# A change to a kernel

A Trainium2 kernel in raw Bass. Each change is traced through the code before it is run; then its result is given, and at the end why.

## The inputs

From the reference program:

~~~python
D_MODEL = 1024
BATCH = 1
SEQ = 512
DEPTH = 2
GRID_W = 64
CTX_LEN = 256
FOUR_GROUPS = 4
FOUR_GC = D_MODEL // 8
FOUR_WIDTH = FOUR_GROUPS * FOUR_GC
NA_HEADS = 8
NA_HEAD_DIM = D_MODEL // 16
NA_WIDTH = NA_HEADS * NA_HEAD_DIM
NA_WIN_ROWS = 8
NA_WIN_COLS = 16
POOL_SIZES = (2, 4, 8, 16)
POOL_GC = D_MODEL // len(POOL_SIZES)
MLP_HIDDEN = 4 * D_MODEL
N_MOD = 6
RMS_EPS = 1e-6
N_EVEN = (DEPTH + 1) // 2
N_ODD = DEPTH // 2
DEPTH_2 = 1
ATTN_HEAD_DIM = 64
ATTN_Q_HEADS = 16
ATTN_KV_HEADS = 2
ATTN_GROUP = ATTN_Q_HEADS // ATTN_KV_HEADS
ATTN_WIDTH = ATTN_Q_HEADS * ATTN_HEAD_DIM
ATTN_KV_WIDTH = ATTN_KV_HEADS * ATTN_HEAD_DIM
WINDOW = 128
ATTN_BLOCK = 128
HGRN_EXPAND = 128
HGRN_HEADS = D_MODEL // HGRN_EXPAND
HGRN_K = HGRN_EXPAND
HGRN_V = D_MODEL // HGRN_HEADS
HGRN_KEY_WIDTH = HGRN_HEADS * HGRN_K
HGRN_WIDTH = HGRN_HEADS * HGRN_V
CHUNK = 64
FFN_HIDDEN = -(-(8 * D_MODEL) // (3 * 256)) * 256
EPS = 1e-6
NEG_INF = -1e30
IN_WIDTH = sum(IN_SPLITS)
def setup_inputs(seed=0):
    out = dict(first_inputs(seed))
    for name, value in second_inputs(seed + 1).items():
        if name != "x":
            out[name + "_2"] = value
    return out
def setup_inputs(seed=0):
    import zlib
    import numpy as np
    out = dict(_drawn_inputs(seed))
    spreads = {}
    factors = {'norm1_g': 5.946,
     'q_norm_g': 8.0,
     'k_norm_g': 8.0,
     'rpb': 8.0,
     'norm_mix_g_2': 4.952,
     'b_in_2': 8.0,
     'attn_sinks_2': 58.927,
     'hgrn_lb_logits_2': 8.0,
     'hgrn_norm_g_2': 8.0,
     'norm_ffn_g_2': 3.247}
    for name, (base, spread) in spreads.items():
        noise = np.random.default_rng([zlib.crc32(name.encode()), seed]).standard_normal(out[name].shape)
        drawn = base * np.exp(spread * noise) if base else spread * noise
        out[name] = __import__('jax').numpy.asarray(drawn.astype(out[name].dtype))
    for name, factor in factors.items():
        out[name] = (out[name] * factor).astype(out[name].dtype)
    return out
~~~

## The kernel

This version passes the check below. Parts that the changes do not touch are left out, as marked.

~~~python
from contextlib import ExitStack
import numpy as np
import concourse.bass as bass
from concourse import mybir
F32 = mybir.dt.float32
F32R = mybir.dt.float32r
ALU = mybir.AluOpType
ACT = mybir.ActivationFunctionType
AX_X = mybir.AxisListType.X
P = 128
D = 1024
KC = D // P
S = 512
L = 256
BC = 256
# ... lines 16 to 26 left out
RAW = 4
PLAN = [("v", 2), ("k", 2), ("q", 2), ("f", 2), ("wout", 4), ("mlp0", 32), ("pool", 4), ("mlp1", 32),
        ("aq", 4), ("akv", 1), ("ga", 8), ("hgrn", 16), ("gb", 8), ("wout2", 4), ("ffn", 34)]
FIRST, _at = {}, 0
for _name, _n in PLAN:
    FIRST[_name] = _at
# ... lines 33 to 40 left out
MOD_EARLY, MOD_MID = 6, 10
C_ID, C_ONH, C_ONE, C_EPS, C_EPSQ, C_ONV, C_SEL, C_END = 0, 128, 256, 257, 258, 259, 387, 389
# ... lines 43 to 45 left out
def build_program(nc, t):
    es = ExitStack()
    with es:
# ... lines 49 to 55 left out
        uh = at("uh", [P, KC, S], F32R, o); o += 16 * KB
        ul = at("ul", [P, KC, S], F32R, o); o += 16 * KB
        sqx = at("sqx", [P, KC, S], F32, 32 * KB)
        mmid0 = at("mmid0", [P, 4, 2 * BC], F32, 24 * KB)
        mmid1 = at("mmid1", [P, 4, 2 * BC], F32, 40 * KB)
        raw = at("raw", [P, RAW, KC, BC], F32, o); o += 32 * KB
        wh = at("wh", [P, 2, KC, BC], F32R, o); o += 16 * KB
        wl = at("wl", [P, 2, KC, BC], F32R, o); o += 16 * KB
# ... lines 64 to 75 left out
        rc = at("rc", [P, 2, 4], F32, o); o += 32
        modf = at("modf", [P, 8, KC, BC], F32, A)
# ... lines 78 to 88 left out
        mraw = at("mraw", [P, 2, 4, 2 * BC], F32, A + 48 * KB)
# ... lines 90 to 107 left out
        acc = at("acc", [P, 2, 2 * BC], F32, A + 88 * KB)
# ... lines 109 to 118 left out
        zt = at("zt", [P, FG, 4, BC], F32, A + 16 * KB)
# ... lines 120 to 155 left out
        bank = [nc.alloc_psum_tensor(f"bank{i}", [P, S], F32) for i in range(8)]
        raw_full = [sem(f"raw_full{i}") for i in range(RAW)]
        split_hi, split_lo = sem("split_hi"), sem("split_lo")
# ... lines 159 to 211 left out
        ones_h = con[:, C_ONH:C_ONH + P]
        ones_v = con[:, C_ONV:C_ONV + P]
        sel = con[:, C_SEL:C_SEL + 2]
        one_col = con[:, C_ONE:C_ONE + 1]
        eps_col = con[:, C_EPS:C_EPS + 1]
        epsq_col = con[:, C_EPSQ:C_EPSQ + 1]
        def f32(x):
# ... lines 219 to 230 stand in the diff
            eng.wait_ge(bank_full[bank_of(b, 1)], used(b, q, per) + 1)
        HN = [("k", 0), ("k", 1), ("kc", 0), ("k", 2), ("k", 3), ("q", 0), ("q", 1), ("q", 2), ("q", 3), ("kc", 1)]
        HN_AFTER = {(3, -1): 0, (3, 0): 1, (3, 1): 2, (4, 0): 3, (4, 1): 4, (5, 0): 5, (5, 1): 6, (6, 0): 7, (6, 1): 8, (7, 0): 9}
        def hn_place(i):
            kind, m = HN[i]
            if kind == "kc":
                return bank[4 + m][:, :], ctx_free, kcT[:, 2 * m:2 * m + 2, :].rearrange("p a n -> p (a n)")
# ... lines 238 to 263 left out
        def mod_bank(p):
            return bank[0] if MOD_EARLY <= 2 * p < MOD_MID else bank[7]
        def mod_part(m):
            if MOD_EARLY <= m < MOD_MID:
# ... lines 268 to 297 left out
            return 0 <= n < HG_HEADS
        PAIRS = [(hp, w) for hp in range(4) for w in range(QT)]
        def by_column(x, lo, n):
            return x.rearrange("p (r c) -> p r c", c=COLS)[:, :, lo:lo + n]
        block = es.enter_context(nc.Block())
        @block.sync
# ... lines 304 to 311 stand in the diff
                    sp.wait_ge(mod0_full, 8)
                else:
                    mod_summed(sp, m - 2, q, per)
                if m == MOD_EARLY:
                    wait_block(sp, 7)
                sp.dma_start(mod_part(m), t["w_modr"][count(m, q, per)]).then_inc(mraw_full[m % 2], 16)
            sp.dma_start(craw[:], t["c_cols"]).then_inc(c_in, 16)
# ... lines 319 to 332 left out
            for b in range(8):
                if 4 <= b + 2 <= 8:
                    load(b + 2, t["w_in"][b + 2] if b < 6 else t["w_out"][0])
                if 2 * b < MOD_EARLY:
# ... lines 337 to 346 left out
                if b == 5:
# ... lines 348 to 350 left out
                    mod_summed(sp, MOD_EARLY - 1)
# ... lines 352 to 356 left out
            for m in range(MOD_EARLY, MOD_MID):
# ... lines 358 to 366 left out
            with sp.Fori(0, 4) as q:
                for j in range(8):
                    if j == 4:
                        sp.wait_ge(ccol_full, 1)
                    load(m0 + j, (t["w1_0"] if j < 4 else t["w2_0"])[4 * q + j % 4], q, 8)
                    if j >= 2:
                        load_mod(MOD0 + j - 2, q, 6)
# ... lines 374 to 380 stand in the diff
            with sp.Fori(0, 4) as q:
                for j in range(8):
                    load(b0 + j, (t["w1_1"] if j < 4 else t["w2_1"])[4 * q + j % 4], q, 8)
            b0 = FIRST["aq"]
            for j in range(5):
                load(b0 + j, t["w_att2"][j])
                if j == 3:
# ... lines 388 to 408 left out
            for j in range(10):
                load(b0 + 24 + j, t["w_gu"][16 + j] if j < 6 else t["w_dn"][8 + j - 6, :, 0:6, :], nk=KC if j < 6 else 6)
            for k in range(KC):
                sp.wait_ge(out_ready, k + 1)
                sp.dma_start(t["out"][:, k, :], fin[:, k, :]).then_inc(out_done, 16)
            sp.wait_ge(out_done, 16 * KC)
        @block.scalar
        def _(act):
            def split(b, q=0, per=0, part=None):
# ... lines 418 to 435 stand in the diff
                    h_wait(act, name, k)
                    if k >= 2:
                        act.wait_ge(sq_added, added(name) + max(k - 2, 1))
                    elif i:
                        act.wait_ge(sum_full, i)
                    act.activation(sq[:, k % 2, 0:n], src[:, k, :], ACT.Square).then_inc(sq_ready, 1)
# ... lines 442 to 452 left out
            def root(name, n=S):
                i = NORM[name]
                act.wait_ge(sum_full, i + 1)
                out, c = (rrow[:, 0, :], P) if name not in ("x", "ctx") else (rc[:, 0, 0:n // P], n // P)
                act.activation(out, norm_banks(name)[0][:, 0:c], ACT.Sqrt, bias=eps_col, scale=P / D).then_inc(root_ready, 1)
            def highs(name, shift, hi, n=S, beside=None, between=None):
                i = NORM[name]
                for k in range(KC):
                    if beside is not None and k in (2, 3):
                        split(beside, part=k - 2)
                    if between is not None and k == 6:
                        between()
                    if name in EARLY and k in (4, 5):
                        split(THIRD[name], part=k - 4)
                    act.wait_ge(t_ready, 8 * i + k + 1)
                    if shift is None:
                        ins = act.activation(hi[:, k, :], tt[:, k % 2, 0:n], ACT.Copy)
# ... lines 470 to 478 left out
            split(0)
            root("x")
            def rows_out(u):
                act.wait_ge(rows_full, u + 1)
                act.activation(modrow[:, u % 2, :], bank[4 + u % 2][:, 0:2 * P], ACT.Copy).then_inc(rows_copied, 1)
# ... lines 484 to 488 left out
            for k in range(KC):
                act.wait_ge(t_ready, k + 1)
                act.activation(uh[:, k, :], tt[:, k % 2, :], ACT.Identity, bias=mx[:, k, 0, 0:1]).then_inc(uhi_ready, 1)
                if k == 3:
                    split(1)
# ... lines 494 to 506 left out
            def hn_root(i):
# ... lines 508 to 510 left out
                if HN[i][0] == "q":
                    act.activation(tt[:, i % 2], bank[6][:], ACT.Sqrt, bias=epsq_col, scale=float(DH)).then_inc(hroot_ready, 1)
                else:
                    act.activation(tt[:, i % 2], bank[6][:], ACT.Sqrt, bias=eps_col).then_inc(hroot_ready, 1)
            for b in range(8):
                if b:
                    split(b + 1)
                if b in (1, 2):
                    act.wait_ge(ctx_full, b)
                    act.activation(vc[:, :, BC * (b - 1):BC * b], bank[3 + b][:].rearrange("p (a n) -> p a n", a=2), ACT.Copy).then_inc(ctx_free, 1)
# ... lines 521 to 523 left out
                for half in range(2):
# ... lines 525 to 531 left out
                    if b < 2:
                        act.wait_ge(bank_full[bi], used(b) + 1)
                        act.activation(vnat[:, 2 * half:2 * half + 2, BC * b:BC * b + BC],
                                       bank[bi][:].rearrange("p (a n) -> p a n", a=2), ACT.Copy).then_inc(bank_free[bi], 1)
                    if b >= 6:
# ... lines 537 to 539 left out
                        act.activation(fT[:, 2 * (b - 6) + half, :], bank[bi][:], ACT.Copy).then_inc(bank_free[bi], 1)
            def y_copy(g):
# ... lines 542 to 544 left out
                act.activation(ysb[:, g % 2], bank[6 + g % 2][:].rearrange("p (a n) -> p a n", a=4), ACT.Copy).then_inc(y_ready, 1)
            y_copy(0)
            for g in range(FG):
# ... lines 548 to 550 left out
                act.activation(uh[:, g, :], bank[4 + g % 2][:], ACT.Copy).then_inc(four_hi, 1)
# ... lines 552 to 557 left out
            def copy_pt(i):
                if i >= 2:
                    act.wait_ge(o_full, i - 1)
                for e in range(2):
                    act.wait_ge(pt_full, 2 * i + e + 1)
                    act.activation(pT[:, i % 2, e, :], bank[6 + e][:], ACT.Copy).then_inc(pt_copied, 1)
            def o_high(hp):
# ... lines 565 to 567 left out
                act.activation(uh[:, 4 + hp, :].rearrange("p (r w c) -> p w r c", r=ROWS, c=QC),
                               bank[2 + hp % 2][:].rearrange("p (w r c) -> p w r c", r=ROWS, c=QC), ACT.Copy).then_inc(o_hi, 1)
# ... lines 570 to 577 left out
            for b in range(8, 12):
                split(b + 1)
# ... lines 580 to 582 left out
            split(FIRST["mlp0"] + 1)
            statistics("mlp0", (7,))
            root("mlp0")
            def mlp(layer, after):
                b0 = FIRST[f"mlp{layer}"]
                def group(q, last=False, first=False):
                    for j in range(8):
                        for half in range(2 if j < 4 else 0):
                            bi, m = bank_of(b0 + j, half), 2 * j + half
                            if first and j == 0:
# ... lines 593 to 600 left out
                        if (not last or j < 7) and not (first and j == 0):
                            split(b0 + j + 2, q, 8)
                        if last and j >= 4:
                            if j < 7 or after not in EARLY:
                                statistics(after, (2 * (j - 4), 2 * (j - 4) + 1))
                            else:
                                statistics(after, (6,))
                                split(b0 + 33)
                                statistics(after, (7,))
                if layer == 0:
                    group(0, first=True)
                with act.Fori(1 - layer, 3) as q:
                    group(q)
                group(3, True)
# ... lines 615 to 620 stand in the diff
            def pool_out(g):
                for half in range(2):
# ... lines 623 to 629 stand in the diff
            for k in range(KC):
                h_wait(act, "mlp1", k)
                act.wait_ge(sum_full, NORM["mlp1"]) if k < 2 else act.wait_ge(sq_summed, k - 1)
                act.activation(sq[:, k % 2], h[:, k, :], ACT.Square).then_inc(sq_ready, 1)
            root("mlp1")
            highs("mlp1", lambda k: mod(1, 3, k), uh)
            mlp(1, "mix2")
            highs("mix2", None, uh)
# ... lines 638 to 640 left out
            for j in range(5):
# ... lines 642 to 650 left out
                if j:
                    split(b0 + j + 2)
# ... lines 653 to 661 left out
            def copy_pt2(i):
# ... lines 663 to 666 left out
                act.activation(pT2[:, i % 2].rearrange("p (e n) -> p e n", e=2)[:, :, 0:w], bank[6][:].rearrange("p (e n) -> p e n", e=2)[:, :, 0:w], ACT.Copy).then_inc(pt2_copied, 1)
            def o2_high(c):
                act.wait_ge(o2_full, 4 * c + 4)
                act.activation(ah[:, c, :], bank[c % 2][:], ACT.Copy).then_inc(o2_hi, 1)
            for i in range(len(ITEMS2) + 3):
# ... lines 672 to 677 left out
                if i >= 8 and i % 8 in (2, 3) and i < len(ITEMS2):
                    split(FIRST["ga"] + 1 + i // 8, part=i % 8 - 2)
            o2_high(KC - 1)
            split(FIRST["ga"] + 5)
            for j in range(4):
# ... lines 683 to 686 left out
                if j < 3:
                    split(FIRST["ga"] + 6 + j)
# ... lines 689 to 716 left out
            def head_turned(n):
# ... lines 718 to 720 left out
                act.activation(krt[:].rearrange("p a n -> p (a n)"), bank[4][:], ACT.Copy).then_inc(krt_copied, 1)
# ... lines 722 to 739 left out
            def head_root(n):
# ... lines 741 to 743 left out
                act.activation(ort[:], bank[4][:], ACT.Sqrt, bias=eps_col).then_inc(oroot_ready, 1)
# ... lines 745 to 747 left out
            for p in periods(1):
                if is_head(p - 2):
                    head_root(p - 2)
                split(qf_block(p) + 1)
# ... lines 752 to 762 left out
                split(qf_block(p) + 2)
# ... lines 764 to 771 left out
            for k in range(KC):
                if k == 3:
                    split(FIRST["gb"] + 3)
                act.wait_ge(yh_ready, k + 1)
                act.activation(ah[:, k, :], yh[:, k, :], ACT.Copy).then_inc(y_hi, 1)
            gate_b(1)
            for g in (2, 3):
                gate_b(g)
                split(FIRST["gb"] + 2 + g)
            for k in range(KC):
                if k % 2 == 0 and k < 6:
                    split(FIRST["gb"] + 6 + k // 2)
                act.wait_ge(merged_ready, k + 1)
                act.activation(uh[:, k, :], merged[:, k, :], ACT.Copy).then_inc(m_hi, 1)
            for j in range(4):
                split(FIRST["wout2"] + j + 1)
# ... lines 788 to 790 left out
            split(FIRST["ffn"] + 1)
            statistics("ffn", (7,))
            root("ffn")
            highs("ffn", None, uh)
# ... lines 795 to 803 left out
            for j in range(24):
                if j % 12 < 8 and j % 2 == 0:
                    gate_units(j, j - 4 * (j // 12))
                if j:
                    split(b0 + j + 2)
            for j in range(10):
                if j < 6 and j % 2 == 0:
# ... lines 811 to 827 stand in the diff
                    if k == 0:
                        continue
                    pool.wait_ge(sq_ready, 8 * i + k + 1)
                    if k == 1:
                        if i:
                            pool.wait_ge(sum_full, i)
                        pool.tensor_tensor(sqs[:, 0:n], sq[:, 0, 0:n], sq[:, 1, 0:n], ALU.add).then_inc(sq_added, 1)
# ... lines 835 to 837 left out
            split(0)
            split(1)
# ... lines 840 to 844 left out
            def fold(g):
# ... lines 846 to 850 left out
                pool.tensor_tensor(ff[:, g, 1, 1:256], up, down, ALU.subtract).then_inc(f_folded, 1)
            for b in range(2, 9):
                split(b)
# ... lines 854 to 875 left out
            for b in range(8, 12):
                split(b + 1)
# ... lines 878 to 880 left out
            def mlp(layer, after):
                def group(q, last=False):
                    for j in range(8):
                        split(FIRST[f"mlp{layer}"] + j + 1, q, 8)
# ... lines 885 to 891 left out
            for b in range(FIRST["pool"], FIRST["pool"] + 4):
                split(b + 1)
            mlp(1, "mix2")
            for b in range(FIRST["aq"], FIRST["hgrn"]):
                split(b + 1)
            with pool.Fori(0, 4) as q:
                for j in range(4):
                    split(FIRST["hgrn"] + j + 1, q, 4)
            for b in range(FIRST["gb"], FIRST["ffn"]):
                split(b + 1)
# ... lines 902 to 905 left out
            with pool.Fori(0, 2) as q:
                for j in range(12):
                    split(FIRST["ffn"] + j + 1, q, 12)
            for j in range(10):
                if j < 9:
                    split(FIRST["ffn"] + 24 + j + 1)
                if j > 6:
                    add_squares("final", (2 * (j - 7), 2 * (j - 7) + 1))
            add_squares("final", (6,))
        @block.tensor
        def _(pe):
            def passes(out, ah_, al_, bh, bl, first, last):
                pe.matmul(out, ah_, bh, start=first, stop=False)
# ... lines 919 to 925 stand in the diff
                    if k == 0 and (per or b >= 2):
# ... lines 927 to 932 stand in the diff
                        last.then_inc(bank_full[bi], 1)
                        if after:
                            after(half)
# ... lines 936 to 942 stand in the diff
                        pe.wait_ge(bank_free[bi], used(b))
# ... lines 944 to 952 stand in the diff
                    pe.matmul(bank[5][:, 0:P], ident, ident, start=True, stop=True)
            def rows(out, src, first, last):
                for a in range(S // P):
                    ins = pe.matmul(out[32 * a:32 * a + 32, 0:P], ones_v[:, 0:32], src[:, P * a:P * a + P], start=first, stop=last, skip_group_check=True)
                return ins
            def row_sum(k):
# ... lines 959 to 974 left out
            def norm_spread(name, n=S):
                i, rms = NORM[name], norm_banks(name)[1]
                pe.wait_ge(rstd_ready, i + 1)
                for a in range(n // P):
                    if name not in ("x", "ctx"):
                        last = pe.matmul(rms[:, P * a:P * a + P], ident[:, 32 * a:32 * a + 1].to_broadcast([P, P]), rrow[:, 1, :], start=True, stop=True)
                    else:
                        last = pe.matmul(rms[:, P * a:P * a + P], rc[:, 1, a:a + 1].to_broadcast([P, P]), ident, start=True, stop=True)
# ... lines 983 to 990 left out
            def first_product(name, b):
                def ready(k):
                    if k == 2:
                        norm_sum(name)
                    if k == 4:
                        norm_spread(name)
                    pe.wait_ge(xlo_ready, 8 * EARLY[name] + k + 1)
                product(b, *plain(name), ready=ready)
            def mod_columns(p, q=0, per=0):
                if per or p:
                    pe.wait_ge(mcol_used, p + per // 2 * q if per else p)
                mod_summed(pe, 2 * p + 1, q, per)
                for a in range(4):
                    last = pe.matmul(mod_bank(p)[:, a:a + 1], acc[:, p % 2, P * a:P * a + P], one_col, start=True, stop=True)
                last.then_inc(mcol_full, 1)
# ... lines 1006 to 1021 left out
                for k in range(KC):
                    g = k % 4
                    last = pe.matmul(bank[4 + u % 2][32 * g:32 * g + 32, 0:2 * P], csilp[:, k, :], modf[:, u, k, :], start=(k < 4), stop=(k >= 4))
                last.then_inc(rows_full, 1)
            def first_columns(u):
                pe.wait_ge(rows_copied, u + 1)
                for e in range(2):
# ... lines 1029 to 1036 stand in the diff
                    for a in range(2):
                        tok = slice(P * (2 * half + a), P * (2 * half + a) + P)
                        out, wh_, wl_ = bank[bi][:, BC * a:BC * a + BC], wh[:, b, k, :], wl[:, b, k, :]
                        pe.matmul(out, uh[:, k, tok], wh_, start=(k == 0 and a == 0), stop=False, skip_group_check=True)
                        pe.matmul(out, uh[:, k, tok], wl_, start=False, stop=False, skip_group_check=True)
                        last = pe.matmul(out, ul[:, k, tok], wh_, start=False, stop=(k == KC - 1 and a == 1), skip_group_check=True)
                    if k == KC - 1:
# ... lines 1044 to 1080 left out
            def beside(b):
                def after(half):
                    if (b, half) in HN_AFTER:
                        head_sum(HN_AFTER[b, half])
                    if (b, half) in MOD_AT:
                        mod_columns(MOD_AT[b, half])
                return after
            for b in range(2):
                for a in range(2):
                    tok = slice(P * a, P * a + P)
                    for k in range(KC):
                        last = passes(bank[4 + b][:, BC * a:BC * a + BC], uch[:, k, tok], ucl[:, k, tok], wh[:, b % 2, k, :], wl[:, b % 2, k, :], k == 0, k == KC - 1)
# ... lines 1093 to 1104 stand in the diff
                product(b, uh, ul, after=beside(b))
            pe.wait_ge(w4_in, 32)
            pe.wait_ge(ctx_free, 4)
            for g in range(FG):
                for a in range(2):
                    last = pe.matmul(bank[4 + g // 2][:, 2 * P * (g % 2) + P * a:2 * P * (g % 2) + P * a + P], cs[:, P * a:P * a + P], w4[:, g, :], start=True, stop=True)
                if g % 2:
                    last.then_inc(cw_full, 1)
            def fourier_y(g):
                if g == 0:
# ... lines 1115 to 1118 left out
                    pe.wait_ge(mcol_used, MOD_EARLY // 2)
# ... lines 1120 to 1136 left out
                for a in range(4):
                    last = pe.matmul(bank[4 + g % 2][:], ysb[:, g % 2, a, :], (dftc if a < 2 else dfts)[:, a % 2, :], start=(a == 0), stop=(a == 3))
                last.then_inc(four_full, 1)
            fourier_y(0)
            for g in range(FG):
                if g < FG - 1:
                    fourier_y(g + 1)
# ... lines 1144 to 1151 stand in the diff
                    pe.wait_ge(four_lo, 4)
                    for n in range(len(HN)):
                        hn_wait_done(pe, n)
                elif i == 1:
                    pe.wait_ge(mcol_used, MOD_MID // 2)
                    for half in range(2):
                        pe.wait_ge(bank_free[bank_of(6, half)], used(6) + 1)
# ... lines 1159 to 1198 left out
            def shift_columns(b):
                pe.wait_ge(raw_full[b % RAW], 16 * (b // RAW + 1))
                for half in range(2):
                    for k in range(KC):
                        last = pe.matmul(bank[4][:, half:half + 1], raw[:, b % RAW, k, P * half:P * half + P], mod(0, 3, k), start=(k == 0), stop=(k == KC - 1))
                last.then_inc(ccol_full, 1)
            for b in range(8, 12):
                if b == 11:
                    shift_columns(FIRST["mlp0"])
                product(b, uh, ul, ready=(lambda k: pe.wait_ge(o_lo, max(k - 3, 1))) if b == 8 else None,
                        after=(lambda half: mod_columns(5) if half == 0 else None) if b == 9 else None)
                if b % 2:
                    mod_columns(6 + (b - 8) // 2)
            def mlp(layer):
                b0, i = FIRST[f"mlp{layer}"], NORM[f"mlp{layer}"]
                def group(q, first=False):
                    for j in range(8):
                        if first and j == 0:
                            first_product("mlp0", b0)
                        elif j < 4:
                            product(b0 + j, uh, ul, q, 8, ready=normed(f"mlp{layer}") if j == (1 if first else 0) else None)
                        else:
                            product(b0 + j, ah, al, q, 8,
                                    ready=(lambda k: pe.wait_ge(a_lo, SQ0 + 32 * layer + k + 1 + 8 * q)) if j == 4 else None)
                        if layer == 0 and j in ((2, 4, 6) if first else (1, 3, 5)):
                            mod_columns(MOD0 // 2 + (j - 1) // 2, q, 6)
# ... lines 1225 to 1231 left out
            for g in range(FG):
                product_by_token(b0 + g, first=2 * g, nk=2, ready=normed("pool"))
# ... lines 1234 to 1249 left out
                last.then_inc(yp_full, 1)
                if m >= 2:
                    row_sum(m - 2)
            normalise("mlp1")
            mlp(1)
            b0 = FIRST["aq"]
            first_product("mix2", b0)
# ... lines 1257 to 1263 stand in the diff
                    pe.wait_ge(bank_free[bi], used(b, q, per))
                    if half == (0 if first_by_token else 1):
                        for a in range(4):
                            tok = slice(P * a, P * a + P)
                            for k in range(KC):
                                last = passes(bank[bi][:, P * a:P * a + P], uh[:, k, tok], ul[:, k, tok], wh[:, b % 2, k, w], wl[:, b % 2, k, w], k == 0, k == KC - 1)
                    else:
                        for k in range(KC):
                            last = passes(bank[bi][:], wh[:, b % 2, k, w], wl[:, b % 2, k, w], uh[:, k, :], ul[:, k, :], k == 0, k == KC - 1)
# ... lines 1273 to 1300 left out
                pe.wait_ge(pt2_copied, i + 1)
                for e in range(2):
                    for a in range(keys2(n) // P):
                        last = pe.matmul(bank[c % 2][64 * e:64 * e + 64, P * n:P * n + P], av[:, max(0, n - 1) + a, 64 * e:64 * e + 64],
                                         pT2[:, i % 2, P * (2 * e + a):P * (2 * e + a) + P], start=(a == 0), stop=(a == keys2(n) // P - 1))
                last.then_inc(o2_full, 1)
            def gate_part(i):
# ... lines 1308 to 1314 stand in the diff
                w = slice(P * half, P * half + P)
                for k in (2 * (i % 4), 2 * (i % 4) + 1):
                    last = passes(bank[7][:], wh[:, b % 2, k, w], wl[:, b % 2, k, w], uh[:, k, :], ul[:, k, :], k == 0, k == KC - 1)
                if i % 4 == 3:
                    last.then_inc(bank_full[bank_of(b, half)], 1)
            for i in range(len(ITEMS2) + 4):
                if i < len(ITEMS2):
# ... lines 1322 to 1329 left out
            for j in range(4, 8):
                product(FIRST["ga"] + j, ah, al, ready=(lambda k: pe.wait_ge(o2_lo, k + 1)) if j == 4 else None)
# ... lines 1332 to 1362 left out
                    w = slice(P * a, P * a + P)
                    pe.matmul(bank[5][:, w], hv[:, n // 2 % 2, a, P * (n % 2):P * (n % 2) + P], att[:, w], start=True, stop=False)
                    for j in (2 * a, 2 * a + 1):
                        c = slice(64 * j, 64 * j + 64)
                        last = pe.matmul(bank[5][:, c], st[:, j, :], qb[:, c], start=False, stop=(j % 2 == 1))
                last.then_inc(oh_full, 1)
            def out_sum(n):
# ... lines 1370 to 1376 stand in the diff
                    for a in range(2):
                        tok = slice(P * (2 * half + a), P * (2 * half + a) + P)
                        for k in range(KC):
                            last = passes(bank[bi][:, BC * a:BC * a + BC], uh[:, k, tok], ul[:, k, tok], wh[:, b % 2, k, :], wl[:, b % 2, k, :], k == 0, k == KC - 1)
                else:
                    w = slice(P * half, P * half + P)
                    for k in range(KC):
                        last = passes(bank[bi][:], wh[:, b % 2, k, w], wl[:, b % 2, k, w], uh[:, k, :], ul[:, k, :], k == 0, k == KC - 1)
# ... lines 1385 to 1399 left out
            for j in range(2, 8):
                if j < 4:
                    product(FIRST["gb"] + j, uh, ul)
                else:
                    product(FIRST["gb"] + j, ah, al, ready=(lambda k: pe.wait_ge(y_lo, k + 1)) if j == 4 else None)
            for j in range(4):
                product(FIRST["wout2"] + j, uh, ul, ready=(lambda k: pe.wait_ge(m_lo, k + 1)) if j == 0 else None)
            b0 = FIRST["ffn"]
            first_product("ffn", b0)
            for q in range(2):
                for j in range(1 - q, 12):
                    if j < 8:
                        product(b0 + 12 * q + j, uh, ul, ready=normed("ffn") if not q and j == 1 else None)
                    else:
                        product(b0 + 12 * q + j, ah, al, ready=(lambda k: pe.wait_ge(z_lo, k + 1 + 8 * q)) if j == 8 else None)
            for j in range(10):
                if j < 6:
                    product(b0 + 24 + j, uh, ul)
                else:
                    product(b0 + 24 + j, ah, al, nk=6, ready=(lambda k: pe.wait_ge(z_lo, 16 + k + 1)) if j == 6 else None)
            normalise("final")
        @block.vector
        def _(dve):
            def norm_factor(name, n=S):
# ... lines 1424 to 1429 left out
                else:
                    dve.reciprocal(rc[:, 1, 0:c], rc[:, 0, 0:c]).then_inc(rstd_ready, 1)
# ... lines 1432 to 1439 left out
            def norm(name, src, gain, shift, hi, lo, n=S):
# ... lines 1441 to 1446 left out
                def low(k):
                    dve.wait_ge(uhi_ready, 8 * i + k + 1)
                    if shift is None:
                        ins = dve.tensor_tensor(lo[:, k, :], tt[:, k % 2, 0:n], f32(hi[:, k, :]), ALU.subtract)
                    else:
                        ins = dve.scalar_tensor_tensor(lo[:, k, :], tt[:, k % 2, 0:n], shift(k), f32(hi[:, k, :]), ALU.add, ALU.subtract)
# ... lines 1453 to 1467 left out
            def plain_lows(name, ks):
                hi, lo = plain(name)
                for k in ks:
                    dve.wait_ge(xhi_ready, 8 * EARLY[name] + k + 1)
                    dve.scalar_tensor_tensor(lo[:, k, :], h[:, k, :], plain_gain(name, k), f32(hi[:, k, :]), ALU.mult, ALU.subtract).then_inc(xlo_ready, 1)
# ... lines 1473 to 1483 left out
            def mod_sum(m, q=0, per=0):
                n, p = (4 * m + 4 * per * q, m // 2 + per // 2 * q) if per else (4 * m, m // 2)
                a, part, k0 = acc[:, m // 2 % 2], mod_part(m), 4 * (m % 2)
                dve.wait_ge(mraw_full[m % 2], 16 * (m // 2 + 1) + 8 * per * q if per else 16 * (m // 2 + 1))
                if m % 2 == 0:
                    if per and m == MOD0:
                        dve.wait_ge(mcol_full, p)
                    elif m >= 4:
                        dve.wait_ge(mcol_full, p - 1)
                    dve.tensor_scalar(a, part[:, 0], csil[:, 0, 0:1], None, ALU.mult).then_inc(macc, 1)
                for k in range(1 - m % 2, 4):
                    dve.wait_ge(macc, n + k)
                    dve.scalar_tensor_tensor(a, part[:, k], csil[:, k0 + k, 0:1], a, ALU.mult, ALU.add).then_inc(macc, 1)
            def mod_store(p, q=0, per=0):
                dve.wait_ge(mcol_full, p + 1 + per // 2 * q if per else p + 1)
                c = 16 + 4 * p
                if per:
                    c = c + 2 * per * q
                    out, b = modc[:, bass.ds(c, 4)], bmod[:, bass.ds(c, 4)]
                else:
                    out, b = modc[:, c:c + 4], bmod[:, c:c + 4]
                dve.tensor_tensor(out, mod_bank(p)[:, 0:4], b, ALU.add).then_inc(mcol_used, 1)
# ... lines 1506 to 1517 left out
            norm("x", h, lambda k: gain_x(k, 0), lambda k: mx[:, k, 0, 0:1], uh, ul)
# ... lines 1519 to 1532 left out
            for p in range(3):
                mod_sum(2 * p)
                mod_sum(2 * p + 1)
                if p:
                    mod_store(p - 1)
            for b in range(3, 8):
                for half in (-1, 0, 1):
                    if (b, half) in HN_AFTER:
                        hn_scale(HN_AFTER[b, half])
                    if (b, half) == (3, 0):
                        mod_store(2)
            for a in range(2):
                dve.wait_ge(cw_full, a + 1)
                dve.tensor_copy(cw[:, 2 * a:2 * a + 2, :].rearrange("p a n -> p (a n)"), bank[4 + a][:]).then_inc(cw_ready, 1)
            mod_sum(MOD_EARLY)
            mod_sum(MOD_EARLY + 1)
# ... lines 1549 to 1559 stand in the diff
                    dve.wait_ge(pt_full, 2 * (i - 2))
                else:
                    dve.wait_ge(four_full, 4)
                for e in range(2):
                    dve.wait_ge(tm_ready, 2 * i + e + 1)
                    dve.tensor_tensor_reduce(sc[:, i % 3, e, :], bank[S_BANKS[i % 2][e]][:], tm[:, i % 2, e, :], -1.0, 3e38, ALU.add, ALU.min,
                                             stat[:, 3 + 10 * (i % 2), e:e + 1]).then_inc(smax, 1)
# ... lines 1567 to 1573 left out
            def o_low(hp):
                dve.wait_ge(o_hi, hp + 1)
                for w in range(QT):
                    out = by_column(ul[:, 4 + hp, :], QC * w, QC)
                    src = bank[2 + hp % 2][:, P * w:P * w + P].rearrange("p (r c) -> p r c", c=QC)
                    last = dve.tensor_tensor(out, src, by_column(f32(uh[:, 4 + hp, :]), QC * w, QC), ALU.subtract)
# ... lines 1580 to 1596 left out
            mod_sum(MOD_MID)
            mod_sum(MOD_MID + 1)
            for b in range(8, 12):
# ... lines 1600 to 1606 left out
                if b == 8:
                    mod_sum(12)
                    mod_store(5)
                    dve.wait_ge(mcol_used, 6)
                    gain_of(2, modc[:, 32:40], vec[:, V_G2:V_G2 + 8])
                    mod_sum(13)
                if b % 2:
                    mod_store(6 + (b - 8) // 2)
                if b in (9, 10):
                    mod_sum(b + 5)
            plain_lows("mlp0", (6, 7))
            dve.wait_ge(mcol_used, MOD0 // 2)
            def mlp(layer):
                b0, n0 = FIRST[f"mlp{layer}"], 32 * layer
                def group(q, last=False, first=False):
                    for j in range(8):
                        if first and j == 0:
                            first_scale("mlp0", b0)
                        if layer == 0 and j < 6:
                            mod_sum(MOD0 + j, q, 6)
                        for half in range(2):
# ... lines 1628 to 1635 left out
                            if first and j == 0:
# ... lines 1637 to 1642 left out
                            dve.tensor_tensor(al[:, m], v1[:, m % 2], f32(ah[:, m]), ALU.subtract).then_inc(a_lo, 1)
                        if layer == 0 and j in ((2, 4, 6) if first else (1, 3, 5)):
                            mod_store(MOD0 // 2 + (j - 1) // 2, q, 6)
                if layer == 0:
                    group(0, first=True)
# ... lines 1648 to 1655 left out
            norm("mlp0", h, lambda k: gm[:, 2, k:k + 1], lambda k: mod(0, 3, k), uh, ul)
# ... lines 1657 to 1663 left out
            norm("pool", h, lambda k: gm[:, 3, k:k + 1], lambda k: mod(1, 0, k), uh, ul)
# ... lines 1665 to 1669 left out
            norm("mlp1", h, lambda k: gm[:, 4, k:k + 1], lambda k: mod(1, 3, k), uh, ul)
            mlp(1)
            dve.tensor_tensor(lbs[:, 0, :], vec[:, V_LB:V_LB + 8], vec[:, V_LB + 8:V_LB + 16], ALU.subtract).then_inc(lb_ready, 1)
            dve.tensor_scalar(lbs[:, 2, :], vec[:, V_BHF:V_BHF + 8], -1.0, None, ALU.mult).then_inc(lb_ready, 0 + 1)
            norm_factor("mix2")
            norm("mix2", h, lambda k: vec[:, V_MIX + k:V_MIX + k + 1], None, uh, ul)
# ... lines 1676 to 1703 left out
            def o2_low(c):
                dve.wait_ge(o2_hi, c + 1)
                dve.tensor_tensor(al[:, c, :], bank[c % 2][:], f32(ah[:, c, :]), ALU.subtract).then_inc(o2_lo, 1)
# ... lines 1707 to 1728 left out
            def merged_low(k):
                dve.wait_ge(m_hi, k + 1)
                dve.tensor_tensor(ul[:, k, :], merged[:, k, :], f32(uh[:, k, :]), ALU.subtract).then_inc(m_lo, 1)
# ... lines 1732 to 1784 left out
            def head_scan(n):
# ... lines 1786 to 1794 left out
                dve.tensor_tensor(ex[:, 0].rearrange("p (j t) -> p j t", t=64), c, c[:, :, 31:32].to_broadcast([P, 8, 64]), ALU.subtract).then_inc(diff_ready, 1)
                dve.tensor_tensor(ex[:, 3].rearrange("p (j t) -> p j t", t=64), c[:, :, 63:64].to_broadcast([P, 8, 64]), c, ALU.subtract).then_inc(diff_ready, 1)
# ... lines 1797 to 1803 left out
            def pair_values(n, half):
# ... lines 1805 to 1810 left out
                dve.tensor_tensor(hv[:, i % 2, 2 * half:2 * half + 2, :], bank[bi][:].rearrange("p (a n) -> p a n", a=2), row.to_broadcast([P, 2, BC]), ALU.add)\
# ... lines 1812 to 1846 left out
            for k in range(KC):
                dve.wait_ge(y_hi, k + 1)
                dve.tensor_tensor(al[:, k, :], yh[:, k, :], f32(ah[:, k, :]), ALU.subtract).then_inc(y_lo, 1)
# ... lines 1850 to 1857 left out
            norm("ffn", h, lambda k: vec[:, V_FFN + k:V_FFN + k + 1], None, uh, ul)
            b0 = FIRST["ffn"]
            dve.memset(stat[:, 4, 0:1], 0.0).then_inc(gz_ready, SQ0)
            def hidden(j, n, m0):
# ... lines 1862 to 1870 left out
                for half in range(2):
# ... lines 1872 to 1877 left out
                    dve.tensor_tensor(al[:, m], gz[:, half], f32(ah[:, m]), ALU.subtract).then_inc(z_lo, 1)
# ... lines 1879 to 1896 left out
def blocks(w, kc=KC):
    rows, cols = w.shape
    return np.ascontiguousarray(w.reshape(rows // P, P, cols // BC, BC).transpose(2, 1, 0, 3))
# ... lines 1900 to 1902 left out
def layout(i):
# ... lines 1904 to 1909 left out
    t["w_modr"] = np.concatenate([i["w_mod"][0][:, 2048:], i["w_mod"][1]], axis=1).reshape(2, 4, P, 20, 2 * BC).transpose(3, 0, 2, 1, 4).reshape(40, P, 4, 2 * BC)
# ... lines 1911 to 1934 left out
    gate, up = (i[n][0].reshape(D, 11, 1, BC) for n in ("w_ffn_gate_2", "w_ffn_up_2"))
    t["w_gu"] = blocks(np.concatenate([gate, up], axis=2).reshape(D, 22 * BC))
# ... lines 1937 to 1939 left out
    t["w_pool"] = i["w_pool"][0].reshape(4, 2, P, BC).transpose(0, 2, 1, 3)
# ... lines 1941 to 1999 left out
~~~

## The check

Each version is built for the chip and then run in the instruction-level simulator with its race detector on. The run must end, and the outputs must be finite and agree with the reference within bounds. A version can fail by a data race, a semaphore race, a deadlock, NaN or inf, wrong values, a read of memory that it has not written, or a refusal by the build. The simulator fills memory that was never written with NaN and refuses most reads of bytes that still belong to an earlier tile. The race detector takes semaphore waits and drains, with what follows from them, as order. Queue order serves between TensorE's matmuls and transposes, except in the row-tile case below; on another engine it does not order a compute instruction's write after an earlier compute instruction's read, whatever the distance. It also counts as data races, when nothing orders them, two engines on one PSUM bank and 32-partition quadrant, reads included; two matmuls from different row tiles of one tiling mode into one bank and quadrant; and two Pool instructions in which different Q7 cores both read or both write the same 16 partitions, the cores being counted from each operand's start partition. A wait on an engine's compute instruction covers its earlier compute instructions. Most reads of SBUF or PSUM bytes last written under another tensor's name are refused, padding included.

## Change 1, to the kernel above

~~~diff
--- before.py
+++ after.py
@@ -219,12 +219,18 @@
             return x.bitcast(F32)
         def mod(layer, j, k):
             return modc[:, 48 * layer + 8 * j + k:48 * layer + 8 * j + k + 1]
+        def place(b, per=0):
+            if chunks_of(b, per) == 2:
+                return b % 2, 2 * ((b - FIRST["pool"]) // 2)
+            return b % 2, 0
         def bank_of(b, half):
             return 2 * (b % 2) + half
         def used(b, q=0, per=0):
             return b // 2 + (per // 2) * q if per else b // 2
         def count(b, q=0, per=0):
             return b + per * q if per else b
+        def lows(b, quarter=4, q=0, per=0):
+            return 4 * b + quarter + 4 * per * q if per else 4 * b + quarter
         def chunks_of(b, per=0):
             return 2 if not per and FIRST["pool"] <= b < FIRST["pool"] + 4 else KC
         def wait_block(eng, b, q=0, per=0):
@@ -304,8 +310,8 @@
         def _(sp):
             def load(b, src, q=0, per=0, nk=KC):
                 if per or b >= RAW:
-                    sp.wait_ge(split_hi, count(b - RAW + 1, q, per))
-                    sp.wait_ge(split_lo, count(b - RAW + 1, q, per))
+                    sp.wait_ge(split_hi, lows(b - RAW, 4, q, per))
+                    sp.wait_ge(split_lo, lows(b - RAW, 4, q, per))
                 sp.dma_start(raw[:, b % RAW, 0:nk, :], src).then_inc(raw_full[b % RAW], 16)
             def load_mod(m, q=0, per=0):
                 if m < 2 and not per:
@@ -374,7 +380,7 @@
             b0 = FIRST["pool"]
             for g in range(FG):
                 load(b0 + g, t["w_pool"][g], nk=2)
-                if g == 0:
+                if g == 1:
                     wait_block(sp, FIRST["pool"] - 1)
                     sp.dma_start(band[:], t["band"]).then_inc(band_in, 16)
             b0 = FIRST["mlp1"]
@@ -418,18 +424,18 @@
                 s = b % RAW
                 nk = chunks_of(b, per)
                 if part == 1:
-                    act.activation(wh[:, b % 2, nk // 2:nk], raw[:, s, nk // 2:nk], ACT.Copy).then_inc(split_hi, 1)
+                    act.activation(wh[:, b % 2, nk // 2:nk], raw[:, s, nk // 2:nk], ACT.Copy).then_inc(split_hi, 4)
                     return
                 act.wait_ge(raw_full[s], 16 * (b // RAW + 1) + 16 * (per // RAW) * q if per else 16 * (b // RAW + 1))
-                if per or b >= 2:
+                slot, c = place(b, per)
+                if (per or b >= 2) and not c:
                     act.wait_ge(bank_full[bank_of(b, 1)], used(b, q, per))
                 if 2 <= b < 4:
                     act.wait_ge(ctx_full, b - 1)
-                nk = chunks_of(b, per)
                 if part == 0:
                     act.activation(wh[:, b % 2, 0:nk // 2], raw[:, s, 0:nk // 2], ACT.Copy)
                     return
-                act.activation(wh[:, b % 2, 0:nk], raw[:, s, 0:nk], ACT.Copy).then_inc(split_hi, 1)
+                act.activation(wh[:, slot, c:c + nk], raw[:, s, 0:nk], ACT.Copy).then_inc(split_hi, 4)
             def squares(name, src, ks, n=S):
                 i = NORM[name]
                 for k in ks:
@@ -615,6 +621,7 @@
                 root(after)
                 if layer == 0:
                     split(b0 + 33)
+                    split(b0 + 34)
             highs("mlp0", lambda k: mod(0, 3, k), uh)
             mlp(0, "pool")
             b0 = FIRST["pool"]
@@ -623,7 +630,10 @@
                     bi = bank_of(b0 + g, half)
                     act.wait_ge(bank_full[bi], used(b0 + g) + 1)
                     act.activation(zt[:, g, 2 * half:2 * half + 2, :], bank[bi][:].rearrange("p (a n) -> p a n", a=2), ACT.Copy).then_inc(bank_free[bi], 1)
-                split(b0 + g + 2)
+                if g == 0:
+                    split(b0 + 3)
+                if g >= 2:
+                    split(b0 + g + 2)
             highs("pool", lambda k: mod(1, 0, k), uh, between=lambda: pool_out(0))
             for g in range(1, FG):
                 pool_out(g)
@@ -811,17 +821,19 @@
                     gate_units(24 + j, 16 + j)
                 if j < 8:
                     split(b0 + 24 + j + 2)
+                if j == 9:
+                    act.activation(rc[:, 0, 0:1], eps_col, ACT.Sqrt)
                 if j >= 6:
                     squares("final", h, (2 * (j - 6), 2 * (j - 6) + 1))
             root("final")
         @block.gpsimd
         def _(pool):
             def split(b, q=0, per=0):
-                pool.wait_ge(split_hi, count(b, q, per) + 1)
+                pool.wait_ge(split_hi, lows(b, 4, q, per))
                 nk = chunks_of(b, per)
+                slot, c = place(b, per)
                 for k in range(0, nk, 2):
-                    last = pool.tensor_tensor(wl[:, b % 2, k:k + 2], raw[:, b % RAW, k:k + 2], f32(wh[:, b % 2, k:k + 2]), ALU.subtract)
-                last.then_inc(split_lo, 1)
+                    pool.tensor_tensor(wl[:, slot, c + k:c + k + 2], raw[:, b % RAW, k:k + 2], f32(wh[:, slot, c + k:c + k + 2]), ALU.subtract).then_inc(split_lo, 8 // nk)
             def add_squares(name, ks, n=S):
                 i, sqs = NORM[name], norm_sqs(name)
                 for k in ks:
@@ -919,7 +931,8 @@
                 pe.matmul(out, ah_, bl, start=False, stop=False)
                 return pe.matmul(out, al_, bh, start=False, stop=last)
             def product(b, xh, xl, q=0, per=0, nk=KC, ready=None, after=None):
-                pe.wait_ge(split_lo, count(b, q, per) + 1)
+                if per:
+                    pe.wait_ge(split_lo, lows(b, 4, q, per))
                 order = [(k, half) for k in range(nk) for half in range(2)] if ready else [(k, half) for half in range(2) for k in range(nk)]
                 for k, half in order:
                     bi = bank_of(b, half)
@@ -927,6 +940,8 @@
                         pe.wait_ge(bank_free[bi], used(b, q, per))
                     if ready and not half:
                         ready(k)
+                    if not per and not half and k % 2 == 0:
+                        pe.wait_ge(split_lo, lows(b, 4 if k + 2 == nk else k // 2 + 1))
                     w = slice(P * half, P * half + P)
                     last = passes(bank[bi][:], wh[:, b % 2, k, w], wl[:, b % 2, k, w], xh[:, k, :], xl[:, k, :], k == 0, k == nk - 1)
                     if k == nk - 1:
@@ -936,7 +951,7 @@
             def normed(name):
                 return lambda k: pe.wait_ge(ulo_ready, 8 * NORM[name] + k + 1)
             def product_by_token(b, first=0, nk=KC, ready=None):
-                pe.wait_ge(split_lo, b + 1)
+                c = place(b)[1]
                 for half in range(2):
                     bi = bank_of(b, half)
                     if b >= 2:
@@ -944,9 +959,12 @@
                     for a in range(2):
                         tok = slice(P * (2 * half + a), P * (2 * half + a) + P)
                         for k in range(nk):
-                            if ready and half == 0 and a == 0:
-                                ready(first + k)
-                            last = passes(bank[bi][:, BC * a:BC * a + BC], uh[:, first + k, tok], ul[:, first + k, tok], wh[:, b % 2, k, :], wl[:, b % 2, k, :], k == 0, k == nk - 1)
+                            if half == 0 and a == 0:
+                                if ready:
+                                    ready(first + k)
+                                if k % 2 == 0:
+                                    pe.wait_ge(split_lo, lows(b, k // 2 + 1 if nk == KC else 4))
+                            last = passes(bank[bi][:, BC * a:BC * a + BC], uh[:, first + k, tok], ul[:, first + k, tok], wh[:, b % 2, c + k, :], wl[:, b % 2, c + k, :], k == 0, k == nk - 1)
                     last.then_inc(bank_full[bi], 1)
             def keep_clock(n):
                 for _ in range(n):
@@ -1029,8 +1047,7 @@
                     last = pe.matmul(bank[4 + u % 2][:, 2 * P + 2 * e:2 * P + 2 * e + 2], modrow[:, u % 2, P * e:P * e + P], sel, start=True, stop=True)
                 last.then_inc(mod0_full, 1)
             def chunk_products(b, k):
-                if k == 0:
-                    pe.wait_ge(split_lo, b + 1)
+                pe.wait_ge(split_lo, lows(b, k // 2 + 1))
                 pe.wait_ge(ulo_ready, k + 1)
                 for half in range(2):
                     bi = bank_of(b, half)
@@ -1093,12 +1110,13 @@
                 last.then_inc(ctx_full, 1)
             mod_columns(0)
             for b in range(2, 8):
-                pe.wait_ge(split_lo, b + 1)
                 if b < 4:
                     pe.wait_ge(ctx_free, b - 1)
                     for half in range(2):
                         w = slice(P * half, P * half + P)
                         for k in range(KC):
+                            if not half and k % 2 == 0:
+                                pe.wait_ge(split_lo, lows(b, k // 2 + 1))
                             last = passes(bank[2 + b][:, L * half:L * half + L], wh[:, b % 2, k, w], wl[:, b % 2, k, w], uch[:, k, :], ucl[:, k, :], k == 0, k == KC - 1)
                     last.then_inc(ctx_full, 1)
                     beside(b)(-1)
@@ -1144,8 +1162,8 @@
                 fourier_out(g)
                 if g == 0:
                     pe.wait_ge(bank_free[bank_of(6, 0)], used(6) + 1)
-                elif g < 3:
-                    mod_columns(MOD_EARLY // 2 + g - 1)
+                elif g % 2:
+                    mod_columns(MOD_EARLY // 2 + g // 2)
             def scores(i):
                 hp, w = PAIRS[i]
                 if i == 0:
@@ -1257,7 +1275,7 @@
             for j in range(1, 4):
                 product(b0 + j, uh, ul, ready=normed("mix2") if j == 1 else None)
             def half_and_half(b, first_by_token, q=0, per=0):
-                pe.wait_ge(split_lo, count(b, q, per) + 1)
+                pe.wait_ge(split_lo, lows(b, 4, q, per))
                 for half in range(2):
                     bi = bank_of(b, half)
                     w = slice(P * half, P * half + P)
@@ -1308,7 +1326,7 @@
                 g = i // 4
                 b, half = FIRST["ga"] + g // 2, g % 2
                 if i % 4 == 0:
-                    pe.wait_ge(split_lo, b + 1)
+                    pe.wait_ge(split_lo, lows(b))
                     if g:
                         pb = FIRST["ga"] + (g - 1) // 2
                         pe.wait_ge(bank_free[bank_of(pb, (g - 1) % 2)], used(pb) + 1)
@@ -1370,7 +1388,7 @@
                 pe.wait_ge(osq_ready, n + 1)
                 pe.matmul(bank[4][:], ones_v, osq[:], start=True, stop=True).then_inc(osum_full, 1)
             def unit(b, half):
-                pe.wait_ge(split_lo, b + 1)
+                pe.wait_ge(split_lo, lows(b))
                 bi = bank_of(b, half)
                 pe.wait_ge(bank_free[bi], used(b))
                 if b < FIRST["gb"] and (b - FIRST["hgrn"]) % 4 == 1:
@@ -1549,11 +1567,10 @@
             for g in range(FG):
                 dve.wait_ge(four_hi, g + 1)
                 dve.tensor_tensor(ul[:, g, :], bank[4 + g % 2][:], f32(uh[:, g, :]), ALU.subtract).then_inc(four_lo, 1)
-                if g == 0:
-                    mod_sum(MOD_EARLY + 2)
-                    mod_sum(MOD_EARLY + 3)
                 if g < 2:
-                    mod_store(MOD_EARLY // 2 + g)
+                    mod_sum(MOD_EARLY + 2 + g)
+                if g % 2:
+                    mod_store(MOD_EARLY // 2 + g // 2)
             def row_max(i):
                 dve.wait_ge(s_full, i + 1)
                 if i >= 3:
~~~

### Trace

1. Hunks in order.
 - Helpers: `place` gives (wh/wl slot, first chunk); `lows` gives split semaphore targets at 4 per block.
 - SP `load`: waits on split_hi/split_lo become `lows(b - RAW, 4, ...)`.
 - SP pool loads: the `band` load moves from after g=0 to after g=1.
 - ACT `split`: increments of 4, target `wh[:, slot, c:c + nk]`, bank_full wait only if `not c`.
 - ACT mlp end: adds `split(b0 + 34)`. pool_out: splits become 47 at g=0, none at g=1, 48 and 49 at g=2, 3.
 - ACT tail: Sqrt into `rc[:, 0, 0:1]` at j=9.
 - Pool `split`: each piece increments split_lo by `8 // nk`.
 - PE `product`, `product_by_token`, `chunk_products`, ctx products: quarter waits. `half_and_half`, `gate_part`, `unit`: `lows(b)`.
 - PE Fourier loop: mod_columns(3), (4) at g=1, 3.
 - DVE Fourier loop: mod_sum(8), (9) at g=0, 1; mod_store(3), (4) at g=1, 3.

2. Starts of blocks from PLAN: v 0, k 2, q 4, f 6, wout 8, mlp0 12, pool 44, mlp1 48, aq 80, akv 84, ga 85, hgrn 93, gb 109, wout2 117, ffn 121.

3. Counts. Block b ends at 4(b+1) on split_hi. On split_lo an 8-chunk block has four pieces of 1, a 2-chunk block one piece of 4; both end at 4(b+1). `load(b)` waits 4(b-4)+4 = 4(b-3), four times the old b-3. In loops `4 * per * q` is 32q for mlp, 16q for hgrn, 48q for ffn, each matching. Split parts: part 0 has no increment, part 1 adds 4. Increments above 1 on a compute instruction are already present in `then_inc(gz_ready, SQ0)`. Counts close.

4. Do ACT and Pool agree on block 44? ACT's last group runs `split(b0+6+2, 3, 8)`, that is b=20 with per=8, so nk=8 and c=0. Pool's j=7 runs `split(20, 3, 8)`, also nk=8: four pieces of 1, ending at 4*20+4+96 = 180 = 4*45. Agreement. Block 44 thus also writes stale raw chunks into wh and wl chunks 2 to 7 of slot 0, which matters for block 46.

5. Block 46: slot 0, c=2, and no bank_full wait. Prior accesses of wh[0, 2:4]: PE product 42, ACT split 44 (write), Pool split 44 (read). Product 42: split 44 waited for bank_full[1] at 22, and ACT passed it earlier. ACT's own write of 44: statistics and their sq_ready increments follow it on ACT, PE consumes them before sum_full, and `root(after)` waits for `sum_full, i + 1` before `split(b0 + 34)`. That orders it.

6. Pool's read in split 44 against ACT's write in split 46: does anything order it? ACT squares k=7 waits `sq_added, added(name) + max(k - 2, 1)`, the fifth add, and the sum needs the adds of the last chunks. Those chunks of h come from product 43. Pool's split 44 is inside its j=7 trip. The exact place of add_squares in Pool's mlp is left out (lines 885 to 891); the printed ffn loop puts each add after that trip's split, with `add_squares("final", (6,))` after the loop. If mlp has the same shape, the add of chunk 6 follows split 44 and the chain Pool, sum_full, ACT closes it. No printed line breaks the chain; this stays the least certain point.

7. Pool's wl[0, 2:4] for 46 waits split_hi 4*47, which follows the same ACT instruction, hence product 42 and the earlier Pool pieces. PE's product 44 reads chunks 0:2 only, disjoint from 2:4.

8. Block 47: slot 1, c=2. Last users of wh[1, 2:4] are block 43. `split(45)` has c=0 and waits bank_full[3] at used(45)=22, which is odd blocks 1 to 43. ACT passes it first. Block 45 touches 0:2 only. Closed.

9. Block 48 has c=0, waits bank_full[1] at 24: even blocks 0 to 46, so products 44 and 46 are both finished before slot 0 is rewritten. Block 49 waits bank_full[3] at 24, odd to 47. ACT sequence 44, 45, 46, 47, 48, 49 equals Pool's sequence (44 in mlp, then `split(b + 1)` for 44 to 47, giving 45 to 48, then mlp1). Order closes.

10. Progress of the pool phase. SP: load 44, load 45, wait_block(43), band, load 46, load 47. ACT split 46 needs load 46, which needs product 43 and the split of 42. ACT has already issued everything product 43 needs before root. ACT split 47 comes in pool_out(0) at k=6 of highs; load 47 needs split_lo for 43, complete. pool_out(2) waits for product 46, whose bank_free at 23 comes from pool_out(0), and whose wl from Pool split 46. No cycle.

11. PE reads `wh[:, b % 2, c + k, :]` with c=2 for 46 and 47, matching `place`. Its target for nk=2 is quarter 4, and block 44's 180 is the same number.

12. Quarter waits in `product`: without ready, half 0 runs k=0..7 first, waiting 4b+1, +2, +3, +4 at k=0, 2, 4, 6; half 1 follows. With ready the order is (k, half), and half 0 precedes half 1 at each k. For nk=6, k=4 takes quarter 4. Piece k of Pool writes chunks k, k+1, so the quarter is enough. wh is covered because Pool waited the full split_hi. chunk_products waits k//2+1 each trip; the ctx products of blocks 0 and 1 come after k=7. For blocks 2 and 3 the wait is at half 0; blocks 4 to 7 wait inside product.

13. Does moving the wait lose an order that other banks relied on? Every product still waits for 4b+1 before its first matmul, which follows ACT's split of b. In first_product, norm_sum runs at k=2, after that wait. Only the later three Pool pieces drop out. Closed.

14. Fourier side. PE: out(0), wait bank_free[0]; out(1), columns(3); out(2); out(3), columns(4). DVE: low(0), sum 8; low(1), sum 9, store 3; low(2); low(3), store 4. sum(8) needs mcol_full 3, columns(2), earlier. store(3) needs mcol_full 4, columns(3), which needs mcol_used 3 and sum 7, both done. columns(4) needs mcol_used 4, store 3, and sum 9; both are at DVE g=1. store(4) needs mcol_full 5, and columns(4) needs nothing later of DVE. No cycle.

15. Bank 0 is written by columns(4) after store 3 has read it, through `mcol_used, p`. scores(1) waits `mcol_used, MOD_MID // 2` = 5, so store 4 has ended. Previously four_full 4 covered sum 9 through columns(4); now it does not. DVE itself waits mcol_full 5 in store(4) before row_max, which restores it there. Waits of Pool or SP around `tm` and the mid loads are left out.

16. The tail Sqrt: output fp32 SBUF, input eps_col, whose constant root("final") also uses. rc[:, 0, :] was last read by the DVE reciprocal of "x"/"ctx", long ordered before. rc has its own 32 bytes by `o += 32`, behind A; nothing printed reads it afterwards. Legal and harmless.

17. Weighing: counts, slots, banks and progress all close. The riskiest new access is ACT's write of wh[0, 2:4] for block 46 without a bank_full wait; `act.wait_ge(sum_full, i + 1)` in root closes it against ACT and, with Pool's adds following its split, against Pool. A data race there or in the left-out Fourier neighbours is the remaining danger. The forecast is a pass.

Verdict before the run: it passes the check (chance of passing: 82 in 100).

### Result

The version passed the check. It also gave the right result on a Trainium2 chip.

## Why change 1 passed

A near version failed with a data race:

~~~text
RaceCondition: Single-core race (core 0)
WRITE(wh_56) without proper synchronization with prior op READ(wh_56) which is Pool instruction #682, but this WRITE is only synchronized with Pool instructions through #681.
Prior Instruction I-3579 :  PL TensorTensor out=[dt.float32r@wl_57_set+3584:[[4096, 128], [1, 512]]] in=[dt.float32@raw_55_set+7680:[[8192, 128], [1, 512]], dt.float32@wh_56_set+3584:[[4096, 128], [1, 512]]] op=AluOpType.subtract  update:S[split_lo]++1
[cut]
~~~

From that version to this one:

~~~diff
--- before.py
+++ after.py
@@ -311,5 +311,5 @@
             def load(b, src, q=0, per=0, nk=KC):
                 if per or b >= RAW:
-                    sp.wait_ge(split_hi, count(b - RAW + 1, q, per))
+                    sp.wait_ge(split_hi, lows(b - RAW, 4, q, per))
                     sp.wait_ge(split_lo, lows(b - RAW, 4, q, per))
                 sp.dma_start(raw[:, b % RAW, 0:nk, :], src).then_inc(raw_full[b % RAW], 16)
@@ -425,5 +425,5 @@
                 nk = chunks_of(b, per)
                 if part == 1:
-                    act.activation(wh[:, b % 2, nk // 2:nk], raw[:, s, nk // 2:nk], ACT.Copy).then_inc(split_hi, 1)
+                    act.activation(wh[:, b % 2, nk // 2:nk], raw[:, s, nk // 2:nk], ACT.Copy).then_inc(split_hi, 4)
                     return
                 act.wait_ge(raw_full[s], 16 * (b // RAW + 1) + 16 * (per // RAW) * q if per else 16 * (b // RAW + 1))
@@ -436,5 +436,5 @@
                     act.activation(wh[:, b % 2, 0:nk // 2], raw[:, s, 0:nk // 2], ACT.Copy)
                     return
-                act.activation(wh[:, slot, c:c + nk], raw[:, s, 0:nk], ACT.Copy).then_inc(split_hi, 1)
+                act.activation(wh[:, slot, c:c + nk], raw[:, s, 0:nk], ACT.Copy).then_inc(split_hi, 4)
             def squares(name, src, ks, n=S):
                 i = NORM[name]
@@ -830,5 +830,5 @@
         def _(pool):
             def split(b, q=0, per=0):
-                pool.wait_ge(split_hi, count(b, q, per) + 1)
+                pool.wait_ge(split_hi, lows(b, 4, q, per))
                 nk = chunks_of(b, per)
                 slot, c = place(b, per)
@@ -942,5 +942,5 @@
                         ready(k)
                     if not per and not half and k % 2 == 0:
-                        pe.wait_ge(split_lo, lows(b, k // 2 + 1))
+                        pe.wait_ge(split_lo, lows(b, 4 if k + 2 == nk else k // 2 + 1))
                     w = slice(P * half, P * half + P)
                     last = passes(bank[bi][:], wh[:, b % 2, k, w], wl[:, b % 2, k, w], xh[:, k, :], xl[:, k, :], k == 0, k == nk - 1)
~~~

The easiest place to break is a product that reads fewer chunks than Pool splits. The down blocks 151 to 154 are multiplied with `nk=6`, but `chunks_of(b, per)` gives them `KC`, so Pool makes four pieces. ACT's `split(153)` rewrites slot 1 of `wh` after `bank_full[bank_of(b, 1)]` reaches `used(153)` = 76, which product 151 raises. That wait covers Pool's reads only as far as PE waited on `split_lo`. `lows(b, 4 if k + 2 == nk else k // 2 + 1)` makes PE take all four at k=4.

The near version had `lows(b, k // 2 + 1)`, so k=4 took quarter 3. Its message shows that gap: synchronized through #681, while #682 reads `wh_56_set+3584`. 3584 is 14·256, slot 1 chunk 6; raw 7680 is 30·256, slot 3 chunk 6. So b is 3 mod 4 and the piece is the fourth. The lines that differ change a wait only for the `nk=6` blocks 151 to 154, and of these only 151 is 3 mod 4, so it is block 151 against ACT's split of 153 (the message does not name the writer). Block 152 has the same gap, against ACT's split of 154. Blocks 153 and 154 also lack the fourth wait, but no later split rewrites their slots.

The `split_hi` edits only rescale increments and waits together. The rule comes from the check and the message: a write needs a semaphore path from another engine's earlier read. The code decides that the path exists.

The trace in hindsight. The forecast was right. Step 12 decided it by recording "For nk=6, k=4 takes quarter 4", but gave only the data reason: "so the quarter is enough". For data, quarter 3 would do, since chunks 0 to 5 are three pieces; the fourth wait orders Pool's last read of `wh` before ACT's split two blocks later. Step 17 therefore ranked the wrong access: "The riskiest new access is ACT's write of wh[0, 2:4] for block 46". The near failure lies in the `nk=6` products.

The other counts recompute: 180, 22, 24, 188. Step 6 rested on Pool's left-out mlp lines, step 15 on left-out waits, and step 16 on the left-out placement of `A`. The pass settles the doubts of steps 6 and 15 for the checker.

To carry over. When one wait on a finished split is broken into waits per piece, check that a consumer reading fewer chunks still waits for the last piece before its completion releases the buffer. Count the producer's reads of the shared source as well as the data the consumer needs.
